# A change to a kernel

A Trainium2 kernel in Tile. Each change is traced through the code before it is run; then its result is given, and at the end why.

## The inputs

From the reference program:

~~~python
D_MODEL = 1024
BATCH = 1
SEQ = 256
DEPTH = 2
DH = 64
QBLK = 128
NSA_HEADS = 8
NSA_GROUPS = 2
NSA_R = NSA_HEADS // NSA_GROUPS
L_CMP = 32
D_CMP = 16
CMP_HIDDEN = 128
L_SLC = 64
N_SEL = 8
WINDOW = 512
MLA_HEADS = 4
MLA_NOPE = 64
MLA_ROPE = 32
MLA_V = 64
MLA_Q_LORA = 384
MLA_KV_LORA = 128
ROPE_THETA = 10000.0
FOX_HEADS = 4
XA_HEADS = 4
MEM_LEN = 256
D_FF = 4 * D_MODEL
T5_BUCKETS = 32
T5_MAX_DIST = 128
NSA_W = NSA_HEADS * DH
NSA_KV = NSA_GROUPS * DH
MLA_W = MLA_HEADS * MLA_V
FOX_W = FOX_HEADS * DH
XA_W = XA_HEADS * DH
IN_SIZES = (NSA_W, NSA_KV, NSA_KV, NSA_KV, NSA_KV, NSA_KV, NSA_KV, 3 * NSA_HEADS,
            MLA_Q_LORA, MLA_KV_LORA, MLA_ROPE,
            FOX_W, FOX_W, FOX_W, FOX_HEADS)
N_IN = sum(IN_SIZES)
DN_ALPHA = (2 * DEPTH) ** 0.25
DN_BETA = (8 * DEPTH) ** -0.25
LN_EPS = 1e-5
RMS_EPS = 1e-6
NEG = -1e30
FORCE = 1e4
kernel_name = 'hybrid_nsa_mla_fox_block'
_drawn_inputs = setup_inputs
def setup_inputs(seed: int = 0) -> dict:
    key = jax.random.key(seed)
    ks = jax.random.split(key, 32)
    L = DEPTH
    def dense(k, shape, fan_in, scale=1.0):
        return jax.random.normal(k, shape, jnp.float32) * (scale * fan_in ** -0.5)
    def normal(k, shape, scale=1.0):
        return jax.random.normal(k, shape, jnp.float32) * scale
    return {
        'x': normal(ks[0], (BATCH, SEQ, D_MODEL)),
        'mem': normal(ks[1], (BATCH, MEM_LEN, D_MODEL)),
        'w_in': dense(ks[2], (L, D_MODEL, N_IN), D_MODEL),
        'cmp_pe': normal(ks[3], (L, 2, L_CMP, DH), 0.1),
        'cmp_w1': dense(ks[4], (L, 2, L_CMP * DH, CMP_HIDDEN), L_CMP * DH),
        'cmp_w2': dense(ks[5], (L, 2, CMP_HIDDEN, DH), CMP_HIDDEN),
        't5_table': normal(ks[6], (T5_BUCKETS, NSA_HEADS), 0.5),
        'mla_q_norm': 1.0 + normal(ks[7], (L, MLA_Q_LORA), 0.02),
        'mla_w_uq': dense(ks[8], (L, MLA_Q_LORA, MLA_HEADS * (MLA_NOPE + MLA_ROPE)), MLA_Q_LORA),
        'mla_kv_norm': 1.0 + normal(ks[9], (L, MLA_KV_LORA), 0.02),
        'mla_w_ukv': dense(ks[10], (L, MLA_KV_LORA, MLA_HEADS * (MLA_NOPE + MLA_V)), MLA_KV_LORA),
        'fox_b_f': jax.random.uniform(ks[11], (L, FOX_HEADS), jnp.float32, 1.0, 6.0),
        'w_gate': dense(ks[12], (L, D_MODEL, 3 * D_MODEL), D_MODEL),
        'w_br_nsa': dense(ks[13], (L, NSA_W, D_MODEL), NSA_W),
        'w_br_mla': dense(ks[14], (L, MLA_W, D_MODEL), MLA_W),
        'w_br_fox': dense(ks[15], (L, FOX_W, D_MODEL), FOX_W),
        'w_mix_out': dense(ks[16], (L, D_MODEL, D_MODEL), D_MODEL, DN_BETA),
        'xa_w_q': dense(ks[17], (L, D_MODEL, XA_W), D_MODEL),
        'xa_w_kv': dense(ks[18], (L, D_MODEL, 2 * XA_W), D_MODEL),
        'xa_w_o': dense(ks[19], (L, XA_W, D_MODEL), XA_W, DN_BETA),
        'mlp_w_up': dense(ks[20], (L, D_MODEL, D_FF), D_MODEL),
        'mlp_w_down': dense(ks[21], (L, D_FF, D_MODEL), D_FF, DN_BETA),
        'ln_g': 1.0 + normal(ks[22], (L, 3, D_MODEL), 0.02),
        'ln_b': normal(ks[23], (L, 3, D_MODEL), 0.02),
    }
def setup_inputs(seed=0):
    import zlib
    import numpy as np
    out = dict(_drawn_inputs(seed))
    spreads = {}
    factors = {'cmp_pe': 7.34, 'mla_q_norm': 8.0, 'mla_kv_norm': 8.0}
    for name, (base, spread) in spreads.items():
        noise = np.random.default_rng([zlib.crc32(name.encode()), seed]).standard_normal(out[name].shape)
        drawn = base * np.exp(spread * noise) if base else spread * noise
        out[name] = __import__('jax').numpy.asarray(drawn.astype(out[name].dtype))
    for name, factor in factors.items():
        out[name] = (out[name] * factor).astype(out[name].dtype)
    return out
~~~

## The kernel

This version passes the check below. Parts that the changes do not touch are left out, as marked.

~~~python
import math
from contextlib import ExitStack
import numpy as np
import concourse.bass as bass
import concourse.tile as tile
from concourse import mybir
F32 = mybir.dt.float32
F32R = mybir.dt.float32r
AF = mybir.ActivationFunctionType
OP = mybir.AluOpType
AX = mybir.AxisListType
PSUM = bass.MemoryType.PSUM
S = 256
D = 1024
L = 2
P = 128
KT = D // P
NFF = 32
NEG = -1e30
ALPHA = (2 * L) ** 0.25
HP = 1
SPL = 512
RAW = 5
WP = 6
RW = 528
RW0 = 271
WW = 400
SIZES = (512, 128, 128, 128, 128, 128, 128, 24, 384, 128, 32, 256, 256, 256, 4)
OFF = np.concatenate([[0], np.cumsum(SIZES)])
(C_NQ, C_KC, C_VC, C_KS, C_VS, C_KW, C_VW, C_GATE, C_CQ, C_CKV, C_KR, C_FQ, C_FK, C_FV, C_FF) = [int(o) for o in OFF[:-1]]
def stream_groups():
    per = [("t1", 2), ("t1", 2), ("misc", 1), ("fq", 2), ("fk", 2), ("t2", 2), ("t2", 2), ("uq", 2),
           ("nq", 2), ("nq", 2), ("nk", 2), ("ncv", 2), ("w1", 2), ("w1", 2)]
# ... lines 34 to 43 left out
def f_units(w, cols):
    k = w.shape[0] // P
    out = []
    for c in cols:
        sub = w[:, c] if not isinstance(c, slice) else w[:, c]
        out.append(sub.reshape(k, P, P).transpose(1, 0, 2).reshape(P, k * P))
    return out
def t_units(w, per):
    k = w.shape[0] // P
    a = w.reshape(k // per, per, P, w.shape[1]).transpose(0, 2, 1, 3)
    return [u.reshape(P, -1) for u in a]
# ... lines 55 to 125 left out
def shape_consts():
# ... lines 127 to 142 left out
    ident = np.eye(P, dtype=f)
# ... lines 144 to 146 left out
    bd = ((k[:, None] % 64) // 16 == np.arange(4)[None, :]).astype(f)
    c["cst"] = np.concatenate([ident, tri, mask, valid, bd], 1).astype(f)
    return c
K_ID, K_TRI, K_MASK, K_VAL, K_BD, K_END = 0, 128, 384, 640, 642, 646
class Halves:
    def __init__(self, tiles):
        self.tiles = tiles
    def __getitem__(self, i):
        return self.tiles[i[1] // 4][:, i[1] % 4, i[2]]
def r(ap):
    return ap.bitcast(F32)
class Kernel:
    def __init__(self, tc, a, out, scratch):
        self.tc, self.nc, self.a, self.out, self.scr = tc, tc.nc, a, out, scratch
        self.groups = [(l, n, k) for l in range(L) for n, k in stream_groups()]
        self.offs = np.concatenate([[0], np.cumsum([k for _, _, k in self.groups])])
        self.loaded, self.split = {}, {}
        self.gi = 0
    def load(self, i):
        if i >= len(self.groups) or i in self.loaded:
            return
        n = self.groups[i][2]
        src = self.a["wst"]
        self.loaded[i] = []
        for k in range(n):
            t = self.raw.tile([P, 1024], F32, name="raw", tag="raw")
            self.nc.sync.dma_start(t, bass.AP(
                tensor=src.tensor, offset=src.offset + (int(self.offs[i]) + k) * P * 1024, ap=[[1024, P], [1, 1024]]))
            self.loaded[i].append(t)
    def split_group(self, i):
        if i >= len(self.groups) or i in self.split:
            return
        self.load(i)
        res = []
        for src in self.loaded[i]:
            if self.groups[i][1] in self.IN_PAGES:
                hi, lo = self.page([P, 1024], F32R, "phi"), self.page([P, 1024], F32R, "plo")
            else:
                hi = self.wp.tile([P, 1024], F32R, name="whi", tag="whi")
                lo = self.wp.tile([P, 1024], F32R, name="wlo", tag="wlo")
            for c in range(0, 1024, SPL):
                h = hi[:, c:c + SPL]
                self.nc.scalar.activation(h, src[:, c:c + SPL], AF.Copy)
                self.nc.vector.tensor_sub(lo[:, c:c + SPL], src[:, c:c + SPL], r(h))
            if self.groups[i][1] == "mem":
                hi, lo = (v.rearrange("p (k t) -> p k t", k=4) for v in (hi, lo))
            res.append((hi, lo))
        self.split[i] = res
    AHEAD_LOAD = 4
    IN_PAGES = ("ut", "t1", "mem")
    AHEAD_SPLIT = 1
    def take(self, name, ahead=None):
        i = self.gi
        assert self.groups[i][1] == name, (self.groups[i], name)
        for j in range(i, i + self.AHEAD_LOAD + 1):
            self.load(j)
        n = self.AHEAD_SPLIT if ahead is None else ahead
        for j in range(i, len(self.groups)):
            paged = self.groups[j][1] in self.IN_PAGES and ahead is None
            if j > i and not paged:
                n -= 1
                if n < 0:
                    break
            self.split_group(j)
        self.gi += 1
        return self.split[i]
    def bank(self, tag, shape):
        return self.ps.tile(shape, F32, name=tag, tag=tag)
    def mm3(self, out, pairs, first=True, last=True):
        mm = self.nc.tensor.matmul
        n = len(pairs)
        for ps, (i, j) in enumerate(((0, 0), (1, 0), (0, 1))):
            for k, (a, b) in enumerate(pairs):
                mm(out, a[i], b[j], start=first and ps == 0 and k == 0,
                   stop=last and ps == 2 and k == n - 1)
    def f_tile(self, out, unit, xT, kt=KT, off=0, cols=P):
        self.mm3(out, [(tuple(u[:, off + k * P:off + k * P + cols] for u in unit),
                        tuple(x[:, k, :] for x in xT)) for k in range(kt)])
    def f_pair(self, name, xT):
        ps = self.bank("mm", [P, 2, S])
        for i, u in enumerate(self.take(name)):
            self.f_tile(ps[:, i, :], u, xT)
        return ps
    def to_hilo(self, hi, lo, src, scale=None):
        nc = self.nc
        if scale is None:
            nc.scalar.activation(hi, src, AF.Copy)
            nc.vector.tensor_sub(lo, src, r(hi))
        else:
            nc.scalar.activation(hi, src, AF.Copy, scale=scale)
            nc.vector.scalar_tensor_tensor(lo, src, scale, r(hi), op0=OP.mult, op1=OP.subtract)
    def page(self, shape, dt, name):
        return self.pg.tile(shape, dt, name=name, tag="pg")
    def half(self, shape, dt, name):
        return self.pg.tile(shape, dt, name=name, tag="hp", bufs=self.NHALF)
    NPAGE = 13
    NHALF = 6
    def first_loads(self):
        nc, c, a = self.nc, self.consts, self.a
        self.xhi = c.tile([P, KT, S], F32R, name="xhi")
        self.xlo = c.tile([P, KT, S], F32R, name="xlo")
        for i in range(4):
            xt = self.half([P, 2, S], F32, "xt")
            nc.sync.dma_start(xt, a["xT"][:, 2 * i:2 * i + 2, :])
            if i % 2 == 0:
                self.load(i // 2)
            ks = slice(2 * i, 2 * i + 2)
            self.to_hilo(self.xhi[:, ks, :], self.xlo[:, ks, :], xt)
            if i % 2 == 0:
                self.split_group(i // 2)
        self.mhalf = c.tile([P, 1], F32, name="mhalf")
        nc.vector.memset(self.mhalf, -0.5)
        self.load(2)
        self.cst = c.tile([P, K_END], F32, name="cst")
        nc.sync.dma_start(self.cst, a["cst"])
        self.ident = self.cst[:, K_ID:K_ID + P]
        self.tri = self.cst[:, K_TRI:K_TRI + 2 * P]
        self.cmask = self.cst[:, K_MASK:K_MASK + 2 * P]
        self.rope_k = c.tile([P, S], F32, name="ropek")
        nc.sync.dma_start(self.rope_k, bass.AP(tensor=a["rope"].tensor, offset=a["rope"].offset, ap=[[0, 2], [S, 64], [1, S]]))
    def bias_tables(self):
        nc, c, a = self.nc, self.consts, self.a
        oh = self.page([33, RW], F32, "oh")
        nc.sync.dma_start(oh, a["oh"])
        t5 = c.tile([33, 8], F32, name="t5")
# ... lines 272 to 274 left out
        for i in range(2):
            ps = self.bank("S", [P, 512])
            nc.tensor.matmul(ps[0:8, 0:264], t5, oh[:, 264 * i:264 * i + 264], start=True, stop=True)
            nc.scalar.activation(rs[:, 264 * i:264 * i + 264], ps[0:8, 0:264], AF.Copy)
        nc.sync.dma_start(self.scr, rs)
    def bias_tables2(self):
        nc, c, a = self.nc, self.consts, self.a
        self.biasq = c.tile([P, 8, S], F32, name="biasq")
        self.biasc = c.tile([P, 2, 8, 16], F32, name="biasc")
        for q in range(4):
            wk = self.page([P, 2, WW], F32, "wskew")
            nc.sync.dma_start(wk, bass.AP(tensor=self.scr.tensor, offset=self.scr.offset + 2 * q * RW,
                                          ap=[[1, P], [RW, 2], [1, WW]]))
            def back(first, *ap):
                return bass.AP(tensor=wk.tensor, offset=wk.offset + first, ap=[list(wk.ap[0])] + [list(v) for v in ap])
            nc.scalar.activation(self.biasq[:, 2 * q:2 * q + 2, :], back(RW0 + P, [WW, 2], [-1, S]), AF.Copy)
            for qb in range(2):
                nc.scalar.activation(self.biasc[:, qb, 2 * q:2 * q + 2, :], back(RW0 - 31 + P * qb, [WW, 2], [-16, 16]), AF.Copy)
        self.xtok = c.tile([P, 2, D], F32, name="xtok")
        nc.sync.dma_start(self.xtok, a["xtok"])
    def layer_consts(self, l):
        nc, a, s = self.nc, self.a, self.small
        self.nrm = s.tile([P, 4], F32, name="nrm", tag="nrm")
        nc.sync.dma_start(self.nrm, a["nrm"][l])
        self.bf = s.tile([P, 4], F32, name="bfox", tag="bfox")
        b = a["bf"]
        nc.sync.dma_start(self.bf, bass.AP(tensor=b.tensor, offset=b.offset + 4 * l, ap=[[0, P], [1, 4]]))
        self.pe = s.tile([P, 2, 2, 16], F32, name="pe", tag="pe")
        nc.sync.dma_start(self.pe, a["pe"][l])
        self.w2 = s.tile([P, 192], F32, name="w2", tag="w2")
        nc.sync.dma_start(self.w2, a["w2"][l])
    def ln_consts(self, l, i):
        nc = self.nc
        res = []
        for n in ("lng", "lnb"):
            t = self.page([P, D], F32, n)
            s = self.a[n]
            nc.sync.dma_start(t, bass.AP(tensor=s.tensor, offset=s.offset + (3 * l + i) * D, ap=[[0, P], [1, D]]))
            res.append(t)
        return res
    def layer_norm(self, *args, **kw):
        with self.tc.high_priority(offset=HP):
            self.layer_norm_(*args, **kw)
    def layer_norm_(self, tb, accs, gb, final=False):
        nc, s = self.nc, self.small
        x = self.xtok[:, tb, :]
        mv = s.tile([P, 8], F32, name="mv", tag="mv", bufs=2)
        for i, ac in enumerate(accs):
            xs = x[:, 512 * i:512 * i + 512]
            nc.vector.scalar_tensor_tensor(xs, xs, ALPHA, ac, op0=OP.mult, op1=OP.add, accum_out=mv[:, i:i + 1])
        nc.vector.tensor_scalar(mv[:, 2:3], mv[:, 0:1], mv[:, 1:2], -1.0 / D, op0=OP.add, op1=OP.mult)
        sq = self.half([P, D], mybir.dt.bfloat16, "lnsq")
        nc.scalar.activation(sq, x, AF.Square, bias=mv[:, 2:3], accum_out=mv[:, 3:4])
        nc.vector.tensor_scalar(mv[:, 4:5], mv[:, 3:4], 1.0 / D, 1e-5, op0=OP.mult, op1=OP.add)
        nc.gpsimd.tensor_tensor(mv[:, 5:6], mv[:, 4:5], self.mhalf, op=OP.pow)
        zc = self.page([P, D], F32, "lnz")
        for i in range(2):
            c = slice(512 * i, 512 * i + 512)
            nc.vector.scalar_tensor_tensor(zc[:, c], x[:, c], mv[:, 2:3], gb[0][:, c], op0=OP.add, op1=OP.mult)
        for i in range(2):
            c = slice(512 * i, 512 * i + 512)
            nc.vector.scalar_tensor_tensor(x[:, c], zc[:, c], mv[:, 5:6], gb[1][:, c], op0=OP.mult, op1=OP.add)
            if final:
                nc.sync.dma_start(self.out[tb * P:(tb + 1) * P, c], x[:, c])
                continue
            ps = self.bank("T", [P, 4, P])
            for k in range(4):
                nc.tensor.transpose(ps[:, k, :], x[:, 512 * i + k * P:512 * i + (k + 1) * P], self.ident)
            ds = (slice(None), slice(4 * i, 4 * i + 4), slice(tb * P, (tb + 1) * P))
            self.to_hilo(self.xhi[ds], self.xlo[ds], ps)
    def probs(self, p_ap, s_ap, bias, sums, nmax):
        nc = self.nc
        t = self.sp.tile([P, 256], F32, name="sb", tag="sb")
        n = s_ap.shape[-1]
        nc.vector.tensor_tensor_reduce(out=t[:, :n], in0=s_ap, in1=bias, scale=-1.0, scalar=3e38,
                                       op0=OP.add, op1=OP.min, accum_out=nmax)
        nc.scalar.activation(p_ap, t[:, :n], AF.Exp, bias=nmax, scale=-1.0, accum_out=sums)
    def attend4(self, qk, bias, v, kbs, o):
        self.weigh(self.soften(qk, bias, kbs), v, kbs, o)
    def soften(self, qk, bias, kbs):
        nc = self.nc
        nk = P * len(kbs)
        sm = self.small.tile([P, 4], F32, name="sm", tag="sm", bufs=4)
        nm = self.small.tile([P, 4], F32, name="nm", tag="nm", bufs=4)
        ptiles = []
        for j in range(2):
            ps = self.bank("S", [P, 2, S])
            pt = self.pp.tile([P, 2, S], F32, name="P", tag="P", bufs=5)
            for i in range(2):
                qk(ps[:, i, :nk], 2 * i + j)
            if bias is None:
                nc.vector.tensor_reduce(out=nm[:, 2 * j:2 * j + 2], in_=ps[:, :, :nk], axis=AX.X, op=OP.max, negate=True)
            for i in range(2):
                c = 2 * j + i
# ... lines 369 to 374 left out
        rc = self.small.tile([P, 4], F32, name="rc", tag="rc", bufs=4)
        nc.vector.reciprocal(rc, sm)
        for c in range(4):
            pa = ptiles[c // 2][:, c % 2, :nk]
            nc.vector.tensor_scalar(pa, pa, rc[:, c:c + 1], None, op0=OP.mult)
        return ptiles
    def weigh(self, ptiles, v, kbs, o):
        nc = self.nc
        pTs = []
        for kb in kbs:
            tp = self.bank("T", [P, 4, P])
            for h in range(4):
                nc.tensor.transpose(tp[:, h, :], ptiles[h % 2][:, h // 2, kb * P:(kb + 1) * P], self.ident)
            pT = self.pp.tile([P, 4, P], F32, name="PT", tag="PT")
            nc.scalar.activation(pT, tp, AF.Copy)
            pTs.append(pT)
        for h in range(4):
            for kb in kbs:
                nc.tensor.matmul(o[64 * (h % 2):64 * (h % 2) + 64, h // 2, :], v(kb, h), pTs[kb][:, h, :],
                                 start=kb == kbs[0], stop=kb == kbs[-1])
    def t_chunk(self, us, acc, x, per, n, tb_outer=True):
        order = [(tb, k) for tb in range(2) for k in range(len(us))]
        if not tb_outer:
            order.sort(key=lambda t: t[1])
        for tb, k in order:
            self.mm3(acc[tb], [(tuple(y[:, per * k + i, tb * P:(tb + 1) * P] for y in x),
                                tuple(z[:, n * i:n * i + n] for z in us[k])) for i in range(per)],
                     first=k == 0, last=k == len(us) - 1)
    def mixer(self, l):
# ... lines 404 to 413 left out
        ss = s.tile([P, 2, 2], F32, name="ss", tag="ss")
        rs = s.tile([P, 2, 2], F32, name="rs2", tag="rs2")
        sq = self.half([P, 512], F32, "sq")
        for tb in range(2):
            nc.scalar.activation(sq[:, :384], acc[tb][:, :384], AF.Square, scale=384.0 ** -0.5, accum_out=ss[:, tb, 0:1])
            nc.scalar.activation(sq[:, 384:], acc[tb][:, 384:], AF.Square, scale=128.0 ** -0.5, accum_out=ss[:, tb, 1:2])
            nc.vector.tensor_scalar(ss[:, tb, :], ss[:, tb, :], 1e-6, None, op0=OP.add)
            nc.gpsimd.tensor_tensor(rs[:, tb, :], ss[:, tb, :], self.mhalf.to_broadcast([P, 2]), op=OP.pow)
            nc.vector.tensor_scalar(ccn[:, tb, :384], acc[tb][:, :384], rs[:, tb, 0:1], None, op0=OP.mult)
            nc.vector.tensor_scalar(ccn[:, tb, 384:], acc[tb][:, 384:], rs[:, tb, 1:2], None, op0=OP.mult)
        ps = self.bank("mm", [P, 512])
        self.f_tile(ps[:, :S], self.take("misc")[0], x)
        msc = self.sp.tile([28, S], F32, name="msc", tag="msc", bufs=1)
        nc.vector.tensor_copy(msc, ps[0:28, :S])
        kro = self.half([P, 2, S], F32, "kro")
        nc.vector.tensor_mul(kro[64:96, 0, :], ps[64:96, :S], self.rope_k[64:96, :])
        nc.vector.tensor_mul(kro[64:96, 1, :], ps[96:128, :S], self.rope_k[96:128, :])
        mq = self.page([96, 4, S], F32, "mq")
        mk = self.page([96, 4, S], F32, "mk")
        nc.vector.tensor_add(mk[64:96, 0, :], kro[64:96, 0, :], kro[64:96, 1, :])
        nc.vector.tensor_copy(mk[64:96, 1:4, :], mk[64:96, 0:1, :].to_broadcast([32, 3, S]))
        chi = self.page([P, 4, S], F32R, "chi")
        clo = self.page([P, 4, S], F32R, "clo")
        for i in range(2):
            tp = self.bank("T", [P, 2, S])
            for k in range(2):
                for tb in range(2):
                    nc.tensor.transpose(tp[:, k, tb * P:(tb + 1) * P], ccn[:, tb, (2 * i + k) * P:(2 * i + k + 1) * P], self.ident)
            for k in range(2):
                kk = 2 * i + k
                w = self.nrm[:, kk:kk + 1]
                nc.scalar.activation(chi[:, kk, :], tp[:, k, :], AF.Copy, scale=w)
                nc.vector.scalar_tensor_tensor(clo[:, kk, :], tp[:, k, :], w, r(chi[:, kk, :]), op0=OP.mult, op1=OP.subtract)
        c = (chi, clo)
        if l == 0:
            self.bias_tables()
        fqk = self.page([P, 2, 2, S], F32, "fqk")
        nc.scalar.activation(fqk[:, 0], self.f_pair("fq", x), AF.Copy, scale=0.125)
        nc.scalar.activation(fqk[:, 1], self.f_pair("fk", x), AF.Copy)
        tp = self.bank("T", [P, 2, 64])
        for tb in range(2):
            nc.tensor.transpose(tp[:, tb, :28], msc[:, tb * P:(tb + 1) * P], self.ident[0:28, 0:28])
        gt = s.tile([P, 2, 8, 3], F32, name="gt", tag="gt")
        nc.scalar.activation(gt, tp[:, :, 0:24].rearrange("p t (h b) -> p t h b", b=3), AF.Tanh, scale=0.5)
        nc.vector.tensor_scalar(gt, gt, 1.0, 0.5, op0=OP.add, op1=OP.mult)
        for tb in range(2):
            nc.vector.tensor_scalar(gt[:, tb, :, 0], gt[:, tb, :, 0], self.cst[:, K_VAL + tb:K_VAL + tb + 1], None, op0=OP.mult)
        z = s.tile([P, 8, 8], F32, name="z", tag="z")
        zz, na, uu, t2, q2, acs, nlf = [z[:, i, :] for i in range(7)]
        nc.vector.tensor_tensor(zz.rearrange("p (t h) -> p t h", t=2), tp[:, :, 24:28],
                                self.bf[:, None, :].to_broadcast([P, 2, 4]), op=OP.add)
        nc.vector.tensor_scalar(na, zz, -1.0, None, op0=OP.mult)
        nc.vector.tensor_tensor(uu, zz, na, op=OP.min)
        nc.scalar.activation(uu, uu, AF.Exp)
# ... lines 468 to 470 left out
        nc.vector.tensor_mul(q2, t2, t2)
        nc.vector.tensor_scalar(acs, q2, 2.0 / 15, 2.0 / 13, op0=OP.mult, op1=OP.add)
        for k in (11, 9, 7, 5, 3, 1):
            nc.vector.tensor_mul(acs, acs, q2)
# ... lines 475 to 481 left out
        nv = self.page([P, 2, 2, 2, 2, 64], F32R, "nv")
        fv = self.half([P, 2, 256], F32, "fv")
        for tb in range(2):
            src = acc[tb][:, 0:256].rearrange("p (b g d) -> p b g d", b=2, g=2)
            self.to_hilo(nv[:, tb, :, :, 0, :], nv[:, tb, :, :, 1, :], src)
            nc.scalar.activation(fv[:, tb, :], acc[tb][:, 256:512], AF.Copy)
        tq = self.bank("T", [P, 2, 4])
        nc.tensor.matmul(tq[:, 0, :], self.tri[:, :P], nlf[:, 0:4], start=True, stop=True)
        nc.tensor.matmul(tq[:, 1, :], self.tri[:, P:], nlf[:, 0:4], start=True, stop=False)
        nc.tensor.matmul(tq[:, 1, :], self.tri[:, :P], nlf[:, 4:8], start=False, stop=True)
        cq = s.tile([P, 2, 4], F32, name="cq", tag="cq")
        nc.vector.tensor_copy(cq, tq)
        fb1 = self.page([P, 4, S], F32, "fb1")
        fb0 = self.half([P, 4, P], F32, "fb0")
        for j in range(2):
            tk = self.bank("T", [P, 2, S])
            for i in range(2):
                h = 2 * j + i
                nc.tensor.matmul(tk[:, i, :], nlf[:, h:h + 1].to_broadcast([P, P]), self.tri, start=True, stop=False)
                nc.tensor.matmul(tk[:, i, P:], nlf[:, 4 + h:5 + h].to_broadcast([P, P]), self.tri[:, :P], start=False, stop=True)
            for i in range(2):
                h = 2 * j + i
                nc.vector.scalar_tensor_tensor(fb1[:, h, :], tk[:, i, :], cq[:, 1, h:h + 1], self.cmask, op0=OP.subtract, op1=OP.add)
                nc.vector.scalar_tensor_tensor(fb0[:, h, :], tk[:, i, :P], cq[:, 0, h:h + 1], self.cmask[:, P:], op0=OP.subtract, op1=OP.add)
        uu_ = self.take("uq")
        def wcol(off, n):
            return tuple(t[:, off % 1024:off % 1024 + n] for t in uu_[off // 1024])
        qs = 96.0 ** -0.5
        for j in range(2):
            ps = self.bank("mm", [P, 2, S])
            for i in range(2):
                h = 2 * j + i
                self.mm3(ps[:, i, :], [(wcol((k * 4 + h) * P, P), tuple(y[:, k, :] for y in c)) for k in range(3)])
            nc.scalar.activation(mq[0:64, 2 * j:2 * j + 2, :], ps[0:64], AF.Copy, scale=qs)
            qro = self.page([P, 2, 2, S], F32, "qro")
            nc.vector.scalar_tensor_tensor(qro[64:96, 0], ps[64:96], qs, self.rope_k[64:96, None, :].to_broadcast([32, 2, S]),
                                           op0=OP.mult, op1=OP.mult)
            nc.vector.scalar_tensor_tensor(qro[64:96, 1], ps[96:128], qs, self.rope_k[96:128, None, :].to_broadcast([32, 2, S]),
                                           op0=OP.mult, op1=OP.mult)
            nc.vector.tensor_add(mq[64:96, 2 * j:2 * j + 2, :], qro[64:96, 0], qro[64:96, 1])
        ckv = tuple(y[:, 3, :] for y in c)
        for j in range(2):
            ps = self.bank("mm", [P, 2, S])
            for i in range(2):
                h = 2 * j + i
                self.mm3(ps[0:64, i, :], [(wcol(1536 + 64 * h, 64), ckv)])
            nc.scalar.activation(mk[0:64, 2 * j:2 * j + 2, :], ps[0:64], AF.Copy)
        mv = self.half([P, 2, 256], F32, "mv")
        ps = self.bank("mm", [P, 2, 256])
        for tb in range(2):
            self.mm3(ps[:, tb, :], [(tuple(y[:, 3, tb * P:(tb + 1) * P] for y in c), wcol(1792, 256))])
        nc.scalar.activation(mv, ps, AF.Copy)
        ofm_hi = self.page([P, 2, 2, S], F32R, "ofmhi")
        ofm_lo = self.page([P, 2, 2, S], F32R, "ofmlo")
        def fox_qk(qb):
            def f(ps, h):
                p = slice(64 * (h % 2), 64 * (h % 2) + 64)
                nc.tensor.matmul(ps, fqk[p, 0, h // 2, qb * P:(qb + 1) * P], fqk[p, 1, h // 2, :ps.shape[-1]], start=True, stop=True)
            return f
        def mla_qk(qb):
            def f(ps, h):
                nc.tensor.matmul(ps, mq[:, h, qb * P:(qb + 1) * P], mk[:, h, :ps.shape[-1]], start=True, stop=True)
            return f
        def fox(qb):
            fb = (lambda h: fb0[:, h, :]) if qb == 0 else (lambda h: fb1[:, h, :])
            o = self.bank("O", [P, 2, P])
            self.attend4(fox_qk(qb), fb, lambda kb, h: fv[:, kb, 64 * h:64 * h + 64], list(range(qb + 1)), o)
            t = slice(qb * P, (qb + 1) * P)
            self.to_hilo(ofm_hi[:, 1, :, t], ofm_lo[:, 1, :, t], o)
        def mla(qb):
            mb = self.cmask[:, P:] if qb == 0 else self.cmask
            o = self.bank("O", [P, 2, P])
            self.attend4(mla_qk(qb), lambda h: mb, lambda kb, h: mv[:, kb, 64 * h:64 * h + 64], list(range(qb + 1)), o)
            t = slice(qb * P, (qb + 1) * P)
            self.to_hilo(ofm_hi[:, 0, :, t], ofm_lo[:, 0, :, t], o)
        ofm = (ofm_hi, ofm_lo)
        nq = [self.page([P, 2, 2, S], F32R, f"nq{i}") for i in range(2)]
        for i in range(2):
            ps = self.f_pair("nq", x)
            fox(i)
            for g in range(2):
                a, b = slice(64 * g, 64 * g + 64), slice(64 - 64 * g, 128 - 64 * g)
                nc.scalar.activation(nq[i][a, :, g, :], ps[a], AF.Copy, scale=0.125)
                nc.vector.scalar_tensor_tensor(nq[i][b, :, g, :], ps[a], 0.125, r(nq[i][a, :, g, :]), op0=OP.mult, op1=OP.subtract)
        nkh = self.page([P, 2, 2, S], F32R, "nkh")
        nkl = self.half([P, 2, S], F32R, "nkl")
        ps = self.f_pair("nk", x)
        mla(0)
        for g in range(2):
            a, b = slice(64 * g, 64 * g + 64), slice(64 - 64 * g, 128 - 64 * g)
            nc.scalar.activation(nkh[a, g], ps[a], AF.Copy)
            nc.scalar.activation(nkh[b, g], ps[a], AF.Copy)
            nc.vector.tensor_sub(nkl[a], ps[a], r(nkh[a, g]))
        def nq_of(g, j, qb):
            return nq[j // 2][:, j % 2, g, qb * P:(qb + 1) * P]
        ps = self.f_pair("ncv", x)
        mla(1)
        xw = self.page([P, 2, 16, 2, 16], F32, "xw")
        xc = [self.page([P, 8, 2, 2, 32], F32R, "xc") for _ in range(2)]
        nc.gpsimd.memset(xw[:, :, :, :, 15:16], 0.0)
        for i in range(2):
            for g in range(2):
                for par in range(2):
                    src = ps[64 * g:64 * g + 64, i, :]
                    src = bass.AP(tensor=src.tensor, offset=src.offset + par, ap=[list(src.ap[0]), [2, 16], [16, 15]])
                    pe = self.pe[64 * g:64 * g + 64, i, par, :]
                    nc.vector.tensor_tensor(xw[64 * par:64 * par + 64, i, :, g, 0:15], src,
                                            pe[:, :, None].to_broadcast([64, 16, 15]), op=OP.add)
            for j in range(2):
                self.to_hilo(xc[j][:, :, i, 0, :], xc[j][:, :, i, 1, :], xw[:, i, 8 * j:8 * j + 8].rearrange("p k g c -> p k (g c)"))
        us = self.take("w1") + self.take("w1")
        ps = self.bank("T", [P, 2, P])
        for z in range(2):
            for k in range(16):
                nc.tensor.matmul(ps, xc[k // 8][:, k % 8].rearrange("p i z c -> p (i z c)"), us[k // 4][z][:, 256 * (k % 4):256 * (k % 4) + 256],
                                 start=z == 0 and k == 0, stop=z == 1 and k == 15)
        hs = s.tile([64, 4, P], F32, name="hs", tag="hs")
        hh, h2, h3, h4 = [hs[:, k, :] for k in range(4)]
        for i in range(2):
            ii = slice(32 * i, 32 * i + 32)
            nc.scalar.activation(h2[ii], ps[64 * i + 32:64 * i + 64, i, :], AF.Copy)
            nc.vector.tensor_add(hh[ii], ps[64 * i:64 * i + 32, i, :], h2[ii])
        nc.vector.tensor_mul(h2, hh, hh)
        nc.vector.tensor_scalar(h2, h2, 0.044715, 1.0, op0=OP.mult, op1=OP.add)
        nc.vector.tensor_mul(h2, h2, hh)
        nc.scalar.activation(h3, h2, AF.Tanh, scale=math.sqrt(2.0 / math.pi))
        nc.vector.scalar_tensor_tensor(h4, h3, 1.0, hh, op0=OP.add, op1=OP.mult)
        tp = self.bank("T", [P, 64])
        nc.tensor.transpose(tp, h4, self.ident[0:64, 0:64])
        geT = s.tile([P, 64], F32, name="geT", tag="geT")
        nc.vector.tensor_copy(geT, tp)
        ge = [geT[:, 0:32], geT[:, 32:64]]
        ps = self.bank("T", [P, 512])
        nc.tensor.matmul(ps[:, 0:32], self.w2[:, 0:128], ge[0], start=True, stop=True)
        kch = s.tile([P, 32], F32R, name="kch", tag="kch")
        kcl = s.tile([P, 32], F32R, name="kcl", tag="kcl")
        self.to_hilo(kch, kcl, ps[:, 0:32], scale=0.5)
        ps = self.bank("T", [P, 512])
        gdm = s.tile([P, 2, 4, 16], F32, name="gdm", tag="gdm")
        nc.vector.tensor_copy(gdm, ge[1].rearrange("p (g c) -> p g c", g=2)[:, :, None, :].to_broadcast([P, 2, 4, 16]))
        nc.tensor.matmul(ps[:, 0:64], gdm.rearrange("p g h c -> p (g h c)"), self.w2[:, 128:192], start=True, stop=True)
        vbd = s.tile([P, 4, 64], F32, name="vbd", tag="vbd")
        for j in range(4):
            nc.vector.tensor_scalar(vbd[:, j, :], ps[:, 0:64], self.cst[:, K_BD + j:K_BD + j + 1], 0.5, op0=OP.mult, op1=OP.mult)
        if l == 0:
            self.bias_tables2()
        pc = self.sp.tile([P, 16, 16], F32, name="pc", tag="pc", bufs=1)
        mc = s.tile([P, 16], F32, name="mc", tag="mc")
        for g in range(2):
            ps = self.bank("S", [P, 2, 4, 16])
            p = slice(64 * g, 64 * g + 64)
            for qb in range(2):
                for j in range(4):
                    c = slice(16 * g, 16 * g + 16)
                    nc.tensor.matmul(ps[:, qb, j, :], nq_of(g, j, qb), kch[:, c], start=True, stop=False)
                    nc.tensor.matmul(ps[:, qb, j, :], nq_of(g, j, qb)[p], kcl[p, c], start=False, stop=True)
            nc.vector.tensor_add(pc.rearrange("p (q h) c -> p q h c", q=2)[:, :, 4 * g:4 * g + 4, :], ps,
                                 self.biasc[:, :, 4 * g:4 * g + 4, :])
        nc.vector.tensor_reduce(out=mc, in_=pc, axis=AX.X, op=OP.max)
        nc.vector.tensor_sub(pc, pc, mc[:, :, None].to_broadcast([P, 16, 16]))
        nc.scalar.activation(pc, pc, AF.Exp)
        nc.vector.tensor_reduce(out=mc, in_=pc, axis=AX.X, op=OP.add)
        nc.vector.reciprocal(mc, mc)
        nc.vector.tensor_mul(mc, mc, gt.rearrange("p t h b -> p (t h) b")[:, :, 0])
        nc.vector.tensor_mul(pc, pc, mc[:, :, None].to_broadcast([P, 16, 16]))
        tp = self.bank("T", [P, 2, P])
        for qb in range(2):
            nc.tensor.transpose(tp[:, qb, :], pc[:, 8 * qb:8 * qb + 8, :].rearrange("p h c -> p (h c)"), self.ident)
        pcT = self.sp.tile([P, 2, P], F32, name="pcT", tag="pcT", bufs=1)
        nc.scalar.activation(pcT, tp, AF.Copy)
        on_hi = self.page([P, 4, S], F32R, "onhi")
        on_lo = self.page([P, 4, S], F32R, "onlo")
        oraws = {}
        def nsa(qb, g):
            nkey = P * (qb + 1)
            if g == 0:
                oraws[qb] = self.half([P, 4, P], F32, "oraw")
            oraw = oraws[qb]
            gp = slice(64 * g, 64 * g + 64)
            o = self.bank("O", [P, 4, P])
            sm = s.tile([P, 4, 2], F32, name="sm2", tag="sm2", bufs=2)
            nm = s.tile([P, 4, 2], F32, name="nm2", tag="nm2", bufs=2)
            pts = []
            for j in range(4):
                h = 4 * g + j
                ps = self.bank("S", [P, 2, S])
                pt = self.pp.tile([P, 2, S], F32, name="P", tag="P", bufs=5)
                q = nq_of(g, j, qb)
                nc.tensor.matmul(ps[:, :, :nkey], q, nkh[:, g, :, :nkey], start=True, stop=False)
                nc.tensor.matmul(ps[:, :, :nkey], q[gp], nkl[gp, :, :nkey], start=False, stop=True)
                for b in range(2):
                    self.probs(pt[:, b, :nkey], ps[:, b, :nkey], self.biasq[:, h, S - nkey:], sm[:, j, b:b + 1], nm[:, j, b:b + 1])
                pts.append(pt)
            rc = s.tile([P, 4, 2], F32, name="rc2", tag="rc2", bufs=2)
            nc.vector.reciprocal(rc, sm)
            nc.vector.tensor_mul(rc, rc, gt[:, qb, 4 * g:4 * g + 4, 1:3])
            for j in range(4):
                for b in range(2):
                    pa = pts[j][:, b, :nkey]
                    nc.vector.tensor_scalar(pa, pa, rc[:, j, b:b + 1], None, op0=OP.mult)
            for b in range(2):
                for kb in range(qb + 1):
                    tp = self.bank("T", [P, 4, P])
                    for j in range(4):
                        nc.tensor.transpose(tp[:, j, :], pts[j][:, b, kb * P:(kb + 1) * P], self.ident)
                    ph = self.pp.tile([P, 4, P], F32R, name="PT", tag="PT")
                    pl = self.pp.tile([P, 4, P], F32R, name="PL", tag="PL")
                    self.to_hilo(ph, pl, tp)
                    v = nv[:, kb, b, g].rearrange("p z d -> p (z d)")
                    nc.tensor.matmul(o, v, ph, start=b == 0 and kb == 0, stop=False, skip_group_check=True)
                    nc.tensor.matmul(o, v, pl, start=False, stop=False, skip_group_check=True)
            for j in range(4):
                nc.tensor.matmul(o[0:64, j, :], vbd[gp, j, :], pcT[gp, qb, :], start=False, stop=True, skip_group_check=True)
            ot = self.half([P, 4, P], F32, "ot")
            nc.scalar.activation(ot[gp], o[64:128], AF.Copy)
            nc.vector.tensor_add(oraw[gp], o[0:64], ot[gp])
            if g == 0:
                return
            qs_ = (slice(None), slice(None), slice(qb * P, (qb + 1) * P))
            self.to_hilo(on_hi[qs_], on_lo[qs_], oraw)
        on = (on_hi, on_lo)
        ac = [self.page([P, 4, S], F32, f"ac{i}") for i in range(2)]
        for jp in range(4):
            th = []
            for i in range(2):
                ps = self.f_pair("gmf", x)
                t = self.sp.tile([P, 2, S], F32, name="tg", tag="tg", bufs=3)
                nc.scalar.activation(t, ps, AF.Tanh, scale=0.5)
                th.append(t)
            nsa(*divmod(jp, 2))
            u = self.take("brmf")[0]
            for i in range(2):
# ... lines 714 to 718 left out
                t = th[i]
                nc.vector.scalar_tensor_tensor(t, t, 1.0, ps, op0=OP.add, op1=OP.mult)
                nc.vector.tensor_add(ac[j // 4][:, j % 4, :], t[:, 0, :], t[:, 1, :])
        gn = [self.page([P, 4, S], F32, f"gn{i}") for i in range(2)]
        for jp in range(4):
            nc.scalar.activation(gn[jp // 2][:, 2 * (jp % 2):2 * (jp % 2) + 2, :], self.f_pair("gn", x), AF.Tanh, scale=0.5)
        mg = [[self.page([P, 4, S], F32R, f"mg{i}{k}") for i in range(2)] for k in range(2)]
        us = None
        for jp in range(4):
# ... lines 728 to 731 left out
            for i in range(2):
                self.f_tile(ps[:, i, :], u, on, kt=4, off=512 * i)
            sl = (slice(None), slice(2 * (jp % 2), 2 * (jp % 2) + 2), slice(None))
            g_, a_ = gn[jp // 2][sl], ac[jp // 2][sl]
            nc.vector.scalar_tensor_tensor(g_, g_, 1.0, ps, op0=OP.add, op1=OP.mult)
            nc.vector.tensor_add(g_, g_, a_)
            self.to_hilo(mg[0][jp // 2][sl], mg[1][jp // 2][sl], g_, scale=0.5)
        gb = self.ln_consts(l, 0)
        acc = [[None, None], [None, None]]
# ... lines 741 to 750 left out
    def cross(self, l):
# ... lines 752 to 754 left out
        m = tuple(Halves([mt[0][z], mt[1][z]]) for z in range(2))
        kx = self.half([P, 2, S], F32, "kx")
        nc.scalar.activation(kx, self.f_pair("xk", m), AF.Copy)
        us = self.take("xq")
        qx = self.half([P, 2, 2, P], F32, "qx")
        pss = [self.bank("mm", [P, 256]) for _ in range(2)]
        self.t_chunk(us, pss, x, 4, 256)
        pts = []
        for tb in range(2):
            qt = self.half([P, 256], F32, "qt")
            with self.tc.high_priority(offset=HP):
                nc.scalar.activation(qt, pss[tb], AF.Copy, scale=0.125)
                tp = self.bank("T", [P, 2, P])
                for k in range(2):
                    nc.tensor.transpose(tp[:, k, :], qt[:, k * P:(k + 1) * P], self.ident)
                nc.scalar.activation(qx[:, tb], tp, AF.Copy)
            def qk(ps, h):
                p = slice(64 * (h % 2), 64 * (h % 2) + 64)
                nc.tensor.matmul(ps, qx[p, tb, h // 2, :], kx[p, h // 2, :], start=True, stop=True)
            with self.tc.high_priority(offset=HP):
                pts.append(self.soften(qk, None, [0, 1]))
        vx = self.half([P, 2, 256], F32, "vx")
        ps = self.bank("mm", [P, 2, 256])
        self.t_chunk(self.take("xv"), [ps[:, tb, :] for tb in range(2)], m, 4, 256)
        nc.scalar.activation(vx, ps, AF.Copy)
        gb = self.ln_consts(l, 1)
        us = self.take("xo")
        accs, heads = [], []
        def out_proj(qb):
            acc = []
            for ch in range(2):
                acc.append(self.bank("mm" if qb == 0 else "S", [P, 512]))
                self.mm3(acc[ch], [(tuple(heads[qb][:, z, k, :] for z in range(2)),
                                    tuple(t[:, 512 * ch:512 * ch + 512] for t in us[k])) for k in range(2)])
            accs.append(acc)
        for qb in range(2):
            o = self.bank("O", [P, 2, P])
            oh = self.half([P, 2, 2, P], F32R, "oxh")
            with self.tc.high_priority(offset=HP):
                self.weigh(pts[qb], lambda kb, h: vx[:, kb, 64 * h:64 * h + 64], [0, 1], o)
                self.to_hilo(oh[:, 0], oh[:, 1], o)
            heads.append(oh)
            if qb == 0:
# ... lines 798 to 801 left out
    def mlp(self, l):
# ... lines 803 to 807 left out
        for p in range(2):
            hs[p] = (self.half([P, 2, S], F32R, "hh"), self.half([P, 2, S], F32R, "hl"))
        self.t_chunk(us, up, x, 2, 512)
        for tb in range(2):
            t = self.sp.tile([P, 512], F32, name="tg", tag="tg", bufs=3)
            nc.scalar.activation(t, up[tb], AF.Relu)
            nc.vector.tensor_mul(t, t, t)
            tp = self.bank("T", [P, 4, P])
            for k in range(4):
                nc.tensor.transpose(tp[:, k, :], t[:, k * P:(k + 1) * P], self.ident)
            for p in range(2):
                self.to_hilo(hs[p][0][:, :, tb * P:(tb + 1) * P], hs[p][1][:, :, tb * P:(tb + 1) * P], tp[:, 2 * p:2 * p + 2, :])
        acc = [[self.bank("S" if tb == 0 else "O", [P, 512]) for ch in range(2)] for tb in range(2)]
        gb = self.ln_consts(l, 2)
        def down(pairs):
            us = [u for p in pairs for u in self.take("dn")]
            if len(pairs) == 1:
                order = [(tb, ch, i) for i in range(2) for tb in range(2) for ch in range(2)]
            else:
                order = [(tb, ch, i) for tb in range(2) for ch in range(2) for i in range(2 * len(pairs))]
            for tb, ch, i in order:
                p, k = pairs[i // 2], i % 2
                self.mm3(acc[tb][ch], [(tuple(y[:, k, tb * P:(tb + 1) * P] for y in hs[p]),
                                        tuple(t[:, 512 * ch:512 * ch + 512] for t in us[i]))],
                         first=p == 0 and k == 0, last=p == 15 and k == 1)
        for p in range(2, 16):
            ps = self.f_pair("up", x)
            t = self.sp.tile([P, 2, S], F32, name="tg", tag="tg", bufs=3)
            nc.scalar.activation(t, ps, AF.Relu)
            nc.vector.tensor_mul(t, t, t)
            hs[p] = (self.half([P, 2, S], F32R, "hh"), self.half([P, 2, S], F32R, "hl"))
            self.to_hilo(*hs[p], t)
            down([p - 2])
        down([14, 15])
        for tb in range(2):
            self.layer_norm(tb, acc[tb], gb, final=l == L - 1)
    def run(self):
        tc = self.tc
        with ExitStack() as es:
            en = es.enter_context
            self.consts = en(tc.tile_pool(name="consts", bufs=1))
            self.small = en(tc.tile_pool(name="small", bufs=1))
            self.raw = en(tc.tile_pool(name="raw", bufs=RAW))
            self.wp = en(tc.tile_pool(name="wp", bufs=WP))
            self.pg = en(tc.tile_pool(name="pg", bufs=self.NPAGE))
            self.sp = en(tc.tile_pool(name="sp", bufs=3))
            self.pp = en(tc.tile_pool(name="pp", bufs=2))
            self.ps = en(tc.tile_pool(name="ps", bufs=2, space=PSUM))
# ... lines 856 to 860 left out
def build(nc, arrays):
    aps = {k: nc.dram_tensor(f"in_{k}_dram", v.shape, F32, kind="ExternalInput").ap() for k, v in arrays.items()}
    out = nc.dram_tensor("out_0_dram", (1, S, D), F32, kind="ExternalOutput").ap()
    scr = nc.dram_tensor("bias_scratch", (8, RW), F32, kind="Internal").ap()
    with tile.TileContext(nc) as tc:
        Kernel(tc, aps, out[0], scr).run()
def kernel(**inputs):
    import concourse.bacc as bacc
    from concourse.bass_utils import run_bass_kernel_spmd
    arrays = lay_out(inputs)
    nc = bacc.Bacc("TRN2", target_bir_lowering=False, num_devices=1)
    build(nc, arrays)
    res = run_bass_kernel_spmd(nc, [{f"in_{k}_dram": v for k, v in arrays.items()}], core_ids=[0])
    return res.results[0]["out_0_dram"]
~~~

## The check

Each version is built for the chip and then run in the instruction-level simulator with its race detector on. The run must end, and the outputs must be finite and agree with the reference within bounds. A version can fail by a data race, a semaphore race, a deadlock, NaN or inf, wrong values, a read of memory that it has not written, or a refusal by the build. The simulator fills memory that was never written with NaN and refuses most reads of bytes that still belong to an earlier tile. Tile gives a tile its slot at its first write; tiles of one tag take their slots in the order in which the code first writes them, while other ready work may be reordered; a deadlock over slots is found when the kernel is built.

## Change 1, to the kernel above

~~~diff
--- before.py
+++ after.py
@@ -589,6 +589,12 @@
                                             pe[:, :, None].to_broadcast([64, 16, 15]), op=OP.add)
             for j in range(2):
                 self.to_hilo(xc[j][:, :, i, 0, :], xc[j][:, :, i, 1, :], xw[:, i, 8 * j:8 * j + 8].rearrange("p k g c -> p k (g c)"))
+        kbh = self.half([P, 2, 4, 64], F32R, "kbh")
+        kbl = self.half([P, 2, 4, 64], F32R, "kbl")
+        def kblk(t, g):
+            return bass.AP(tensor=t.tensor, offset=t.offset + 256 * g, ap=[list(t.ap[0]), [80, 4], [1, 16]])
+        for t in (kbh, kbl):
+            nc.gpsimd.memset(r(t), 0.0)
         us = self.take("w1") + self.take("w1")
         ps = self.bank("T", [P, 2, P])
         for z in range(2):
@@ -613,9 +619,8 @@
         ge = [geT[:, 0:32], geT[:, 32:64]]
         ps = self.bank("T", [P, 512])
         nc.tensor.matmul(ps[:, 0:32], self.w2[:, 0:128], ge[0], start=True, stop=True)
-        kch = s.tile([P, 32], F32R, name="kch", tag="kch")
-        kcl = s.tile([P, 32], F32R, name="kcl", tag="kcl")
-        self.to_hilo(kch, kcl, ps[:, 0:32], scale=0.5)
+        for g in range(2):
+            self.to_hilo(kblk(kbh, g), kblk(kbl, g), ps[:, None, 16 * g:16 * g + 16].to_broadcast([P, 4, 16]), scale=0.5)
         ps = self.bank("T", [P, 512])
         gdm = s.tile([P, 2, 4, 16], F32, name="gdm", tag="gdm")
         nc.vector.tensor_copy(gdm, ge[1].rearrange("p (g c) -> p g c", g=2)[:, :, None, :].to_broadcast([P, 2, 4, 16]))
@@ -627,16 +632,21 @@
             self.bias_tables2()
         pc = self.sp.tile([P, 16, 16], F32, name="pc", tag="pc", bufs=1)
         mc = s.tile([P, 16], F32, name="mc", tag="mc")
+        ps = self.bank("S", [P, 2, S])
         for g in range(2):
-            ps = self.bank("S", [P, 2, 4, 16])
-            p = slice(64 * g, 64 * g + 64)
-            for qb in range(2):
-                for j in range(4):
-                    c = slice(16 * g, 16 * g + 16)
-                    nc.tensor.matmul(ps[:, qb, j, :], nq_of(g, j, qb), kch[:, c], start=True, stop=False)
-                    nc.tensor.matmul(ps[:, qb, j, :], nq_of(g, j, qb)[p], kcl[p, c], start=False, stop=True)
-            nc.vector.tensor_add(pc.rearrange("p (q h) c -> p q h c", q=2)[:, :, 4 * g:4 * g + 4, :], ps,
-                                 self.biasc[:, :, 4 * g:4 * g + 4, :])
+            gp = slice(64 * g, 64 * g + 64)
+            for j in range(4):
+                nc.tensor.matmul(ps[0:64, g, :], kbh[:, g, j, :], nq[j // 2][:, j % 2, g, :], start=j == 0, stop=False)
+            for j in range(4):
+                nc.tensor.matmul(ps[0:64, g, :], kbl[gp, g, j, :], nq[j // 2][gp, j % 2, g, :], start=False, stop=j == 3)
+        sT = self.half([64, 2, S], F32, "sT")
+        nc.scalar.activation(sT, ps[0:64], AF.Copy)
+        tp = self.bank("T", [P, 2, 2, 64])
+        for qb in range(2):
+            for g in range(2):
+                nc.tensor.transpose(tp[:, qb, g, :], sT[:, g, qb * P:(qb + 1) * P], self.ident[0:64, 0:64])
+        nc.vector.tensor_add(pc.rearrange("p h c -> p (h c)"), tp.rearrange("p q g n -> p (q g n)"),
+                             self.biasc.rearrange("p q h c -> p (q h c)"))
         nc.vector.tensor_reduce(out=mc, in_=pc, axis=AX.X, op=OP.max)
         nc.vector.tensor_sub(pc, pc, mc[:, :, None].to_broadcast([P, 16, 16]))
         nc.scalar.activation(pc, pc, AF.Exp)
~~~

### Trace

1. The hunks, in order.
- Hunk 1 adds `kbh` and `kbl`, F32R tiles [128, 2, 4, 64] of tag "hp", the view `kblk`, and a GpSimd `memset` of each through `r(t)`.
- Hunk 2 removes `kch` and `kcl`. `to_hilo` now writes `kblk(kbh, g)` and `kblk(kbl, g)` from a broadcast of the "T" bank `ps`.
- Hunk 3 replaces two "S" tiles and 32 small matmuls with one "S" tile [128, 2, 256] and 16 matmuls. It adds `sT` (tag "hp", [64, 2, 256]), four transposes into a "T" tile [128, 2, 2, 64], and one `tensor_add` into `pc`.

2. Do the new tiles change a size? `kbh` holds 2·4·64·4 = 2048 bytes per partition and `sT` holds 2·256·4 = 2048. Both equal `xt` [P, 2, S] of the same tag, so the slot size stays. The "S" tile is 2048 bytes, one bank. The "T" tile is 1024 bytes. Removing `kch` and `kcl` frees a little SBUF.

3. Does `kblk` stay inside the tile and form the block diagonal? The element offset is 256g + 80a + c, for a in 0..3 and c in 0..15. Since 80a + c = 64a + (16a + c), this is `t[:, g, a, 16a + c]`. For g = 0 the runs are 0–15, 80–95, 160–175 and 240–255. For g = 1 the last element is 256 + 240 + 15 = 511, the last of 512. Dim 0 is `list(t.ap[0])`, so no later step crosses a partition. The memset covers all 512 elements first, so the matmuls read only written bytes.

4. Do six "hp" slots suffice (`NHALF = 6`)? Tiles of the tag in first-write order in `mixer`: `sq`, `kro`, `fv`, `fb0`, `mv`, `nkl`, `kbh`, `kbl`, `sT`, `ot`, `oraw`, then `lnsq` in the layer norm.
- `sq` and `kro` are last used early. `fv` and `fb0` are last read in `fox(1)` and `fox(0)`, and `mv` in `mla(1)`. All of these stand before the memsets and need nothing that comes after them.
- `nkl` lives until the last `nsa`. At `sT` the live set is `nkl`, `kbh`, `kbl`, `sT`, which is four.
- In `nsa` the set is `nkl`, up to two `oraw`, and `ot`, once `kbh`, `kbl` and `sT` are released.
- The opening lines of `mixer` are left out; `ccn` comes from there and is last read by the early transposes.
Four live tiles against six slots gives no cycle.

5. Can the memsets stall the GpSimd queue? The instruction before them is `nc.gpsimd.memset(xw[:, :, :, :, 15:16], 0.0)`, and the one after is a `pow` in `layer_norm_`. The memsets wait for a free slot, released by accesses traced earlier. The layer norm follows the `pc` path anyway. No wait points backwards.

6. Are the scores the same numbers? For g = 0, `nq` holds hi in partitions 0–63 and lo in 64–127; for g = 1 the halves swap, so hi is always in `gp`. The old pair computed q·`kch` over 128 partitions plus q_hi·`kcl`[p].
- New hi matmul j: the stationary operand `kbh[:, g, j, :]` is [128, 64], nonzero only in columns 16j..16j+15. The moving operand is [128, 256]. Output row 16j + c receives the sum for head j, key c, over all 256 tokens, and the other rows receive zero.
- New lo matmul j: contraction over `gp`, 64 partitions, both operands starting at 64g. This is q_hi·k_lo.
After eight matmuls, row 16j + c holds the transposed old score.

7. Does the second group's `start` spoil the first? Both groups write partitions 0–63 of one bank, g = 0 in columns 0–255 and g = 1 in columns 256–511. The Trainium skill, "PSUM — Partial Sum Buffer", states that a first matmul clears written-bits, not data, over the bank on the quadrants it writes, and that matmuls complete in program order. Group 0 ends with `stop=j == 3` before group 1 begins. Its data survives and nothing adds to it again. The groups are never open together.

8. Do two row tiles write one bank at once? The same page warns that different row tiles must not. The PE order is hi(g0) ×4 on rows 0–127, lo(g0) ×4 on rows 0–63, hi(g1) ×4 on rows 0–127, lo(g1) ×4 on rows 64–127. The two 64-row sets are never neighbours; four full-array matmuls stand between them, and each overlaps the rows of both. The four transposes all use rows 0–63. This suspicion closes on that order.

9. Does the layout of `tp` match `pc` and `biasc`? `sT` copies `ps[0:64]`, both halves written. Each transpose takes [64, 128] with `self.ident[0:64, 0:64]` and gives [128, 64]. The flat index of `tp` is 128qb + 64g + 16j + c = (8qb + 4g + j)·16 + c. That is `pc` with head index 8q + h, and `biasc[:, q, h, c]` with h = 4g + j. First element: qb 0, head 0. Middle: index 192 is qb 1, g 1, head 4, on all three. Last: 255. The add has one PSUM input and one SBUF input, both from partition 0.

10. Is every writer of the new F32R operands of the right type? `kbh` and `kbl` are read as F32R stationary operands in whole 64-column blocks.
- The diagonal blocks are written by `to_hilo` with F32R outputs, `activation(hi, ...)` and `scalar_tensor_tensor(lo, ...)`.
- The other 48 columns of each block, three quarters of what the matmul reads, are written only by `nc.gpsimd.memset(r(t), 0.0)`, whose output is an F32 bitcast.
- In the printed kernel, `r(...)` appears only on inputs, and every F32R matmul operand has an F32R writer. Zero padding goes through the F32 tile `xw` and then `to_hilo` into `xc`.
- The Trainium skill, "DMA: Bandwidth & Descriptors", says a float32r destination always casts, so F32R is treated as a distinct produced format. Whether the build demands an F32R output type from each producer, the Trainium skill does not say.
- The value zero is the same in both types, so the simulator's numbers are unaffected. Only a refusal is at stake, and no line closes it.

11. The output shape of the matmuls: `ps[0:64, g, :]` has 64 columns of weights and N = 256. `self.mm3(ps[0:64, i, :], [(wcol(1536 + 64 * h, 64), ckv)])` has these same extents and type, and the output starts at partition 0, matching column tile 0. The broadcast PSUM source is a read with step 0 at 4-byte alignment, the sole PSUM input. The removed block carried only Tile-made waits, which are regenerated for the new tiles.

12. Weighing. Indices, slots, accumulation groups, row tiles and values all close on quoted lines. One point stays open: F32R matmul operands whose bytes are produced by an F32-typed memset, the only such writer in the printed kernel. A refusal there would come at build time, before any run, on every schedule. If the build accepts it, the version should pass; the riskiest remaining access is the shared "S" bank, closed by `stop=j == 3` preceding the next `start`. The forecast leans to a refusal by the build.

Verdict before the run: the build refuses it (chance of passing: 40 in 100).

### Result

The version failed with a data race.

~~~text
PsumBankConflict: PSUM bank conflict (core 0): PE WRITE(S_1295) and the earlier PE WRITE(S_1295) both use PSUM bank 4, partitions 0-31, and nothing orders them: the earlier instruction is PE instruction #688 and engine PE is only synchronized with PE instructions through #679. PSUM collision: two Tensor Engine matmuls from different row tiles (stationary operands at SBUF partitions 0 and 64, tiling mode 64x128) write the same PSUM bank quadrant (partitions 0-63 and 0-63) without ordering. The PE array runs different row tiles of one tiling mode concurrently; on trn2 this is NRT error 1004 (PSUM_COLLISION) at 4 or more fp32 columns per matmul and silently wrong sums at 1-2 columns.
Prior Instruction I-1303 :  PE Matmult out=[dt.float32@S_1295_set:[[512, 64], [1, 256]]] in=[dt.float32r@nq1_686_set+512:[[1024, 64], [1, 256]], dt.float32r@kbl_1174_set+192:[[512, 64], [1, 64]]] start_tensor_calc=False stop_tensor_calc=True tile_size=(64, 64) tile_position=(0, 0) 
Current Instruction I-1308 :  PE Matmult wait:S[DVE_49]>=204 out=[dt.float32@S_1295_set+256:[[512, 64], [1, 256]]] in=[dt.float32r@nq0_685_set+65792:[[1024, 64], [1, 256]], dt.float32r@kbl_1174_set+33024:[[512, 64], [1, 64]]] start_tensor_calc=False stop_tensor_calc=False tile_size=(64, 64) tile_position=(64, 0) 
~~~

## Trying a fix

The message pairs two TensorE writes to bank 4. The prior one, I-1303, PE #688, reads `kbl` at +192 on rows from 0: the lo matmul of g = 0, j = 3. The current one, I-1308, reads `kbl` at 33024 = 64·512 + 256 on rows from 64: lo, g = 1, j = 0. Both write partitions 0–63. Change 1 put both groups in one "S" tile; the removed lines used one per g. Step 8 met this pair and closed it on four hi matmuls between, but these are queue order only: PE is synchronized through #679, and I-1308 waits on DVE alone. Repair must give each row tile its own bank or a real wait. A bank per g restores the old separation and keeps the block-diagonal matmuls. The printed `nkl[gp]` and `vbd[gp]` users already have one tile per g.

~~~diff
--- before.py
+++ after.py
@@ -633,13 +633,13 @@
         pc = self.sp.tile([P, 16, 16], F32, name="pc", tag="pc", bufs=1)
         mc = s.tile([P, 16], F32, name="mc", tag="mc")
-        ps = self.bank("S", [P, 2, S])
+        sT = self.half([64, 2, S], F32, "sT")
         for g in range(2):
+            ps = self.bank("S", [P, S])
             gp = slice(64 * g, 64 * g + 64)
             for j in range(4):
-                nc.tensor.matmul(ps[0:64, g, :], kbh[:, g, j, :], nq[j // 2][:, j % 2, g, :], start=j == 0, stop=False)
+                nc.tensor.matmul(ps[0:64, :], kbh[:, g, j, :], nq[j // 2][:, j % 2, g, :], start=j == 0, stop=False)
             for j in range(4):
-                nc.tensor.matmul(ps[0:64, g, :], kbl[gp, g, j, :], nq[j // 2][gp, j % 2, g, :], start=False, stop=j == 3)
-        sT = self.half([64, 2, S], F32, "sT")
-        nc.scalar.activation(sT, ps[0:64], AF.Copy)
+                nc.tensor.matmul(ps[0:64, :], kbl[gp, g, j, :], nq[j // 2][gp, j % 2, g, :], start=False, stop=j == 3)
+            nc.scalar.activation(sT[:, g, :], ps[0:64, :], AF.Copy)
         tp = self.bank("T", [P, 2, 2, 64])
         for qb in range(2):
~~~

Each "S" tile now takes lo matmuls from a single row tile, and the tag's two banks keep the groups apart; a later tile on either bank waits for the copy into `sT`. Tag "hp" keeps its order and count, and `sT` is written in both halves before the transposes. The F32 memset, feared in step 10, evidently got through the build. What remains is a fault in the values or later code that the first run never reached. Chance of passing: 88 in 100.

The patched version passed the check.

The pass confirms that one "S" tile per g closes the reported conflict, and that no second fault fails the check; the patched version was not run on a chip. It is a cure: the two row tiles no longer share a bank. It gives up the single score tile and its single copy. "Repair must give each row tile its own bank or a real wait" is too narrow: lo matmuls contracting over all 128 partitions leave no row tile.

## Why change 1 failed

The Trainium skill, "PSUM — Partial Sum Buffer", has the deciding rule: different row tiles must not write one bank at the same time, and software has to synchronize them. Before the change, `ps = self.bank("S", [P, 2, 4, 16])` inside the g loop protected these lines. A write at 256 fp32 columns that does overlap on a chip raises PSUM_COLLISION; whether these two overlap across four full-array matmuls was not run.

The trace in hindsight. Step 8 found the right pair and closed it wrongly: "four full-array matmuls stand between them, and each overlaps the rows of both." It took queue order for synchronization. The diff itself showed the loss: the `bank("S", ...)` call moved out of `for g in range(2)`, while `kbl[gp, g, j, :]` starts at partitions 0 and 64. Step 11's "carried only Tile-made waits" is false as well, since the removed block also carried the separate bank per g. Steps 10 and 12 ranked the `memset(r(t), 0.0)` first; the build accepted it, and the patched version keeps it. Step 12 named the shared bank but closed it with `stop=j == 3`, which concerns accumulation groups, not collisions; its count of row tiles among the points that close is false with step 8. Its "If the build accepts it, the version should pass" is false too: the build accepted it and the run failed. The index counts of steps 3 and 9 hold.

To carry over. When a change merges per-group PSUM tiles into one bank, list the start partition and row count of each matmul's stationary operand. If two different row tiles of one tiling mode write the same bank and quadrant, look for a real synchronization between them; other matmuls queued in between do not count as one.
